# A change to a kernel

A Trainium2 kernel in raw Bass. Each change is traced through the code before it is run; then its result is given, and at the end why.

## The inputs

From the reference program:

~~~python
D_MODEL = 1024
BATCH = 1
SEQ = 4096
DEPTH = 1
CHUNK = 64
HEAD_DIM = 64
A_HEADS = 8
A_LEFT_CHUNKS = 8
A_BAND = (A_LEFT_CHUNKS + 1) * CHUNK
REL_CLIP = 128
B_HEADS = 8
B_KV_HEADS = 2
WINDOW = 128
B_LEFT_CHUNKS = WINDOW // CHUNK - 1
ROPE_THETA = 500000.0
ROT_DIM = HEAD_DIM // 4
D_A = A_HEADS * HEAD_DIM
D_B = B_HEADS * HEAD_DIM
D_BKV = B_KV_HEADS * HEAD_DIM
D_MIX = D_A + D_B
IN_SPLITS = (D_A, D_A, D_A, D_A, D_B, D_BKV, D_BKV, D_B)
D_IN = sum(IN_SPLITS)
PLE_DIM = 256
DN_ALPHA = (2 * DEPTH) ** 0.25
DN_BETA = (8 * DEPTH) ** -0.25
LN_EPS = 1e-5
kernel_name = "hybrid_chunked_relbias_swa_sink_deepnorm"
_drawn_inputs = setup_inputs
def setup_inputs(seed: int = 0) -> dict:
    key = jax.random.key(seed)
    ks = jax.random.split(key, 12)
    f32 = jnp.float32
    x = jax.random.normal(ks[0], (BATCH, SEQ, D_MODEL), f32)
    p = jax.random.normal(ks[1], (DEPTH, BATCH, SEQ, PLE_DIM), f32)
    positions = jnp.broadcast_to(jnp.arange(SEQ, dtype=jnp.int32)[None, :], (BATCH, SEQ))
    col_scales = (1.0, 1.0, DN_BETA, 1.0, 1.0, 1.0, DN_BETA, 1.0)
    col_scale = jnp.concatenate([jnp.full((n,), sc, f32) for n, sc in zip(IN_SPLITS, col_scales)])
    w_in = jax.random.normal(ks[2], (DEPTH, D_MODEL, D_IN), f32) * (D_MODEL ** -0.5) * col_scale
    rel_bias = jax.random.normal(ks[3], (DEPTH, A_HEADS, 2 * REL_CLIP + 1), f32) * 0.1
    sinks = jax.random.normal(ks[4], (DEPTH, B_HEADS), f32) * 0.5
    w_out = jax.random.normal(ks[5], (DEPTH, D_MIX, D_MODEL), f32) * (D_MIX ** -0.5) * DN_BETA
    ln_g = 1.0 + 0.02 * jax.random.normal(ks[6], (DEPTH, D_MODEL), f32)
    ln_b = 0.02 * jax.random.normal(ks[7], (DEPTH, D_MODEL), f32)
    w_ple_proj = jax.random.normal(ks[8], (DEPTH, PLE_DIM, D_MODEL), f32) * (PLE_DIM ** -0.5)
    w_ple_gate = jax.random.normal(ks[9], (DEPTH, D_MODEL, D_MODEL), f32) * (D_MODEL ** -0.5)
    return {"x": x, "p": p, "positions": positions, "w_in": w_in, "rel_bias": rel_bias,
            "sinks": sinks, "w_out": w_out, "ln_g": ln_g, "ln_b": ln_b,
            "w_ple_proj": w_ple_proj, "w_ple_gate": w_ple_gate}
def setup_inputs(seed=0):
    import zlib
    import numpy as np
    out = dict(_drawn_inputs(seed))
    spreads = {}
    factors = {'rel_bias': 22.336, 'sinks': 31.967, 'w_out': 2.887, 'ln_g': 7.508, 'ln_b': 7.858}
    for name, (base, spread) in spreads.items():
        noise = np.random.default_rng([zlib.crc32(name.encode()), seed]).standard_normal(out[name].shape)
        drawn = base * np.exp(spread * noise) if base else spread * noise
        out[name] = __import__('jax').numpy.asarray(drawn.astype(out[name].dtype))
    for name, factor in factors.items():
        out[name] = (out[name] * factor).astype(out[name].dtype)
    return out
~~~

## The kernel

This version passes the check below. Parts that the changes do not touch are left out, as marked.

~~~python
import numpy as np
import concourse.bass as bass
from concourse import mybir
from contextlib import ExitStack
D_MODEL, SEQ, CHUNK, HEAD = 1024, 4096, 64, 64
A_HEADS, A_LEFT, REL_CLIP = 8, 8, 128
B_HEADS, B_KV = 8, 2
THETA, ROT = 500000.0, 16
PLE = 256
LN_EPS = 1e-5
ALPHA = 2.0 ** 0.25
SCALE = HEAD ** -0.5
# ... lines 13 to 26 left out
NT = SEQ // P
# ... lines 28 to 31 left out
PART = NT // PARTS
# ... lines 33 to 35 left out
A_TURN = 2 * NT
# ... lines 37 to 53 left out
def a_unit(turn, i, lag):
    v = i - lag
    if v >= A_TURN or (v < 0 and isinstance(turn, int) and turn == 0):
        return None
    return A_TURN * turn + v, v % A_TURN // NT, v % NT
def build(nc, xT, x, pT, pos, w_in, rel_rev, sinks, w_out, w_gate, w_ple, ln_g, ln_b, rope_const, out):
# ... lines 60 to 62 left out
    with ctx:
        def sem(name):
            return ctx.enter_context(nc.semaphore(name))
# ... lines 66 to 99 left out
        av = sb("av", [P, 2, NT, P], f32r)
# ... lines 101 to 131 left out
        lng, lnb = (sb(n, [P, D_MODEL]) for n in ("lng", "lnb"))
        h = sb("h", [P, 3, D_MODEL])
        stage.close()
        setup = sem("setup")
        ident_ready = sem("ident_ready")
        consts_loaded = sem("consts_loaded")
        setup_stored = sem("setup_stored")
        setup_step = sem("setup_step")
        bias_stored = sem("bias_stored")
        p_over, b_over = sem("p_over"), sem("b_over")
        x_loaded = [sem(f"x_loaded{i}") for i in range(X_RING)]
        x_hi_done, x_split = sem("x_hi_done"), sem("x_split")
        w_loaded = sem("w_loaded")
        w_hi_done, w_split = sem("w_hi_done"), sem("w_split")
        acc_done, acc_free = sem("acc_done"), sem("acc_free")
        unit_act = sem("unit_act")
        unit_stored = [sem(f"unit_stored{i}") for i in range(2)]
        bq_stored = [sem(f"bq_stored{i}") for i in range(2)]
        rope_row, rope_step, rope_done = sem("rope_row"), sem("rope_step"), sem("rope_done")
        trig_loaded = [sem(f"trig_loaded{i}") for i in range(2)]
        first_loaded = [sem(f"first_loaded{i}") for i in range(PARTS)]
        job_loaded = [sem(f"job_loaded{i}") for i in range(2)]
        scores_done, scores_used = sem("scores_done"), sem("scores_used")
        shift_ready, exp_done, recip_ready = sem("shift_ready"), sem("exp_done"), sem("recip_ready")
        normed = [sem(f"normed{i}") for i in range(2)]
        probsT_done, probsT_hi, probsT_split = sem("probsT_done"), sem("probsT_hi"), sem("probsT_split")
        values_done, y_low_ready, y_summed = sem("values_done"), sem("y_low_ready"), sem("y_summed")
        y_gated = sem("y_gated")
        gate_loaded = [sem(f"gate_loaded{i}") for i in range(QSLOTS)]
        y_stored = [sem(f"y_stored{i}") for i in range(QSLOTS)]
        bq_loaded = [sem(f"bq_loaded{i}") for i in range(JB)]
        bk_loaded, bv_loaded = ([sem(f"{n}_loaded{i}") for i in range(2)] for n in ("bk", "bv"))
        bscores_done, bmax_done, bshift_ready = sem("bscores_done"), sem("bmax_done"), sem("bshift_ready")
        bexp_done, bden_step, bnormed = sem("bexp_done"), sem("bden_step"), sem("bnormed")
        bprobsT_done, bprobsT_hi, bprobsT_split = sem("bprobsT_done"), sem("bprobsT_hi"), sem("bprobsT_split")
        bv_done = sem("bv_done")
        bv_ready = sem("bv_ready")
        bvalues_done, by_low_ready, by_summed = sem("bvalues_done"), sem("by_low_ready"), sem("by_summed")
        by_gated = sem("by_gated")
        bgate_loaded = [sem(f"bgate_loaded{i}") for i in range(2)]
        by_stored = [sem(f"by_stored{i}") for i in range(2)]
        cw_loaded = [sem(f"cw_loaded{i}") for i in range(STRIPS)]
        cw_hi_done, cw_split = sem("cw_hi_done"), sem("cw_split")
        ln_loaded = sem("ln_loaded")
        y_loaded, p_loaded = ([sem(f"{n}_loaded{i}") for i in range(2)] for n in ("y", "p"))
        xn_loaded = sem("xn_loaded")
        y_hi_done, y_split = sem("y_hi_done"), sem("y_split")
        p_hi_done, p_split = sem("p_hi_done"), sem("p_split")
        mix_done, h_done = sem("mix_done"), sem("h_done")
        hT_done, hT_hi_done, hT_split = sem("hT_done"), sem("hT_hi_done"), sem("hT_split")
        ple_done, gate_done, sig_done = sem("ple_done"), sem("gate_done"), sem("sig_done")
        ple_gated, h2_done = sem("ple_gated"), sem("h2_done")
        ln_step, normalized, scaled = sem("ln_step"), sem("normalized"), sem("scaled")
        shifted = sem("shifted")
        inverse_done, root_done = sem("inverse_done"), sem("root_done")
        out_stored = [sem(f"out_stored{i}") for i in range(3)]
        def split_after(r, units):
            return range(2 * r, 2 * r + 2) if units == 4 and r < 2 else range(r, r + 1) if units == 8 and r < 4 else ()
        def x_after(r):
            return range(2 * (r - 1), 2 * r + (2 if r == 7 else 0)) if r > 0 else ()
        def wait_head(eng, turn, s, t):
            if isinstance(turn, int) and turn == 0 and s == 0:
                if t % PART == 0:
                    eng.wait_ge(first_loaded[t // PART], 16 * (9 if t == 0 else 7))
            elif t == 0:
                eng.wait_ge(job_loaded[s], 144 * (turn + s))
        block = ctx.enter_context(nc.Block())
        @block.sync
        def _(sp):
            for sm in (*unit_stored, *bq_stored, *y_stored, *by_stored, *out_stored):
                sp.sem_inc(sm, 16)
            def load_panel(col, width):
                sp.dma_start(w_raw[:, :, 0:width],
                             w_in[:, bass.ds(col, width)].rearrange("(k p) n -> p k n", p=P)).then_inc(w_loaded, 16)
            load_panel(COL_QK, PW)
            def store_unit(unit, slot, dst, n=2):
                sp.wait_ge(acc_free, unit + 9)
                src = stage_out[:, slot, 0:n, :]
                if n == 1:
                    src = stage_out[:, slot, 0, :]
                sp.dma_start(dst, src).then_inc(unit_stored[slot], 16)
            def load_x_piece(half, c):
                j, kp = c // 4, c % 4
                sp.wait_ge(x_split, half * X_CHUNKS + max(c - X_RING + 1, 0) + 2)
                sp.dma_start(x_raw[:, c % X_RING, :, :],
                             xT[2 * kp * P:2 * kp * P + 2 * P, half * HALF + j * TB:half * HALF + j * TB + TB]
                             .rearrange("(k p) t -> p k t", p=P)).then_inc(x_loaded[c % X_RING], 16)
            def load_bias(head, s, done):
                for r0, n in ((0, 192), (64, 256)):
                    sp.dma_start(bias[r0:r0 + 64, s, NBW - 256:NBW - 256 + n],
                                 bias_q_d[bass.ds(head * P + r0, 64), 0:n]).then_inc(done, 16)
            def load_job(head, s, piece, done, t0=0, t1=NT):
                cols = slice(t0 * P, t1 * P)
                if piece < 4:
                    dst, c, r0 = ((aq_hi, 0, 0), (aq_hi, 0, HEAD), (aq_lo, 1, 0), (aq_lo, 1, HEAD))[piece]
                    sp.dma_start(dst[r0:r0 + HEAD, s, cols].bitcast(f32), qk_d[c, bass.ds(head * HEAD, HEAD), cols]
                                 ).then_inc(done, 16)
                elif piece < 6:
                    c = piece - 4
                    sp.dma_start(ak[c * HEAD:c * HEAD + HEAD, s, cols].bitcast(f32),
                                 qk_d[c, bass.ds(D_A + head * HEAD, HEAD), cols]).then_inc(done, 16)
                else:
                    sp.dma_start(av[:, s, t0:t1, :].bitcast(f32),
                                 v_d[cols, bass.ds(head, 1), :, :].rearrange("(t p) h c d -> p t (h c d)", p=P)
                                 ).then_inc(done, 16)
            def first_head(part):
                for piece in range(7):
                    load_job(0, 0, piece, first_loaded[part], part * PART, (part + 1) * PART)
# ... lines 240 to 350 left out
            def stage_a(it, load_next):
                for s in range(2):
                    quad0 = 16 * it + 8 * s
                    head = 2 * it + s
                    more = load_next or s == 0
                    for q in range(QUADS):
# ... lines 357 to 361 left out
                        elif more:
                            load_gate(head + 1, q + QSLOTS - QUADS)
                        if q == 0 and more:
                            load_job(head + 1, 1 - s, 4, job_loaded[1 - s])
                            load_job(head + 1, 1 - s, 5, job_loaded[1 - s])
                        if q == 1 and more:
                            load_job(head + 1, 1 - s, 6, job_loaded[1 - s])
                        if q == QUADS - 2 and load_next:
                            sp.wait_ge(scores_used, A_TURN * it + NT * s + NT + 1)
# ... lines 371 to 376 left out
                        if not more:
# ... lines 378 to 383 left out
                            if q == QUADS - 2:
                                sp.wait_ge(scores_used, A_HEADS * NT + 1)
# ... lines 386 to 408 left out
                sp.wait_ge(by_gated, u + 1)
                sp.dma_start(g_b[:, u % 2, :, :], gated_rows(g_d, u)).then_inc(bgate_loaded[u % 2], 16)
            load_bgate(0)
            load_bk(0, 1)
            load_bv(0, 1)
            strips = ([w_out[k * P:k * P + P, :] for k in range(KT)] + [w_gate[k * P:k * P + P, :] for k in range(KT)]
                      + [w_ple[k * P:k * P + P, :] for k in range(2)])
            def load_strip(n):
                sp.dma_start(strip[:, n % STRIPS, :], strips[n]).then_inc(cw_loaded[n % STRIPS], 16)
            def load_tile(t, s):
                sp.dma_start(y_raw[:, s, :, :], y_d[:, bass.ds(t * P, P)].rearrange("(k p) t -> p k t", p=P)
                             ).then_inc(y_loaded[s], 16)
                sp.dma_start(p_raw[:, s, :, :], pT[:, bass.ds(t * P, P)].rearrange("(k p) t -> p k t", p=P)
                             ).then_inc(p_loaded[s], 16)
            def load_x(t):
                sp.dma_start(x_nat[:, :], x[bass.ds(t * P, P), :]).then_inc(xn_loaded, 16)
            def more_strips(n0, count):
                for n in range(n0, n0 + count):
                    sp.wait_ge(cw_split, n - STRIPS + 1)
                    load_strip(n)
            GROUP = 2 * B_UNITS
            strip_steps = [step for step in range(5 * B_ALL // 8, B_ALL) if step % 4 in (1, 2)][:STRIPS]
            for step in range(B_ALL + B_DRAIN - 1):
                group, since = step // GROUP, step % GROUP
                if step % 4 == 3 and group + 1 < 4:
                    sp.wait_ge(bscores_done, step + 1)
                    load_bq(group + 1, since // 4, 0)
                if step % 4 == 0 and 0 < step < 3 * GROUP + 1:
                    load_bq((step - 1) // GROUP + 1, (step - 1) % GROUP // 4, 1)
                if group in (1, 2) and since in (1, 2):
                    load_bk(1, group - 1, (since - 1,))
                if group in (1, 2) and since == 5:
                    sp.wait_ge(bv_done, B_UNITS * group)
                    load_bv(1, group - 1)
                if step in strip_steps:
                    load_strip(strip_steps.index(step))
                u = step - B_DRAIN + 1
                if u == B_ALL - 3:
                    sp.wait_ge(bvalues_done, B_ALL)
                    for stored in by_stored:
                        sp.wait_ge(stored, 16 * (3 * GROUP // 2 + 1))
                    load_tile(0, 0)
                if u == B_ALL - 2:
                    more_strips(STRIPS + DRAIN_LOADS, 2)
                if u >= 0:
                    if u + 1 < B_ALL:
                        load_bgate(u + 1)
                    sp.wait_ge(by_gated, u + 3)
                    sp.dma_start(gated_rows(y_d, u), y_b[:, u % 2, :, :, :].rearrange("p h c q -> p h (c q)")
                                 ).then_inc(by_stored[u % 2], 16)
                n = step - B_ALL + STRIPS
                if STRIPS <= n < STRIPS + DRAIN_LOADS:
                    more_strips(n, 1)
            def store_out(t, slot):
                sp.wait_ge(shifted, t + 1)
                sp.dma_start(out[bass.ds(t * P, P), :], h[:, slot, :]).then_inc(out_stored[slot], 16)
            load_x(0)
            more_strips(STRIPS + DRAIN_LOADS + 2, 1)
            load_tile(1, 1)
            more_strips(STRIPS + DRAIN_LOADS + 3, len(strips) - STRIPS - DRAIN_LOADS - 3)
            sp.wait_ge(by_stored[0], 16 * 33)
            sp.wait_ge(by_stored[1], 16 * 33)
            sp.sem_inc(b_over, 1)
            sp.wait_ge(cw_split, len(strips))
            for dst, src in ((lng, ln_g), (lnb, ln_b)):
                sp.dma_start(dst[:, :], bass.AP(tensor=src.tensor, offset=0, ap=[[0, P], [1, D_MODEL]])
                             ).then_inc(ln_loaded, 16)
            def stage_c(t, i, more):
                if more > 1:
                    sp.wait_ge(p_split, t + 1)
                    load_tile(t + 2, i % 2)
                if more > 0:
                    sp.wait_ge(h_done, t + 1)
                    load_x(t + 1)
                store_out(t, i % 3)
            with sp.Fori(0, 5) as it:
                for i in range(6):
                    stage_c(6 * it + i, i, 2)
            stage_c(30, 0, 1)
            stage_c(31, 1, 0)
            for slot, count in ((0, 11), (1, 11), (2, 10)):
                sp.wait_ge(out_stored[slot], 16 * count + 16)
        @block.gpsimd
        def _(pool):
            pool.memset(ident[:, :], 0.0).then_inc(setup_step, 1)
            pool.wait_ge(setup_step, 1)
            pool.affine_select(out=ident[:, :], in_=ident[:, :], compare_op=ALU.not_equal, fill=1.0, base=0,
                               pattern=[[-1, P]], channel_multiplier=1).then_inc(ident_ready, 1)
            pool.dma_start(rope_c[:, :], rope_const).then_inc(consts_loaded, 16)
            for g in range(SEQ // TB):
                pool.dma_start(work[ROT * g:ROT * g + ROT, 0, :].bitcast(i32),
                               bass.AP(tensor=pos.tensor, offset=TB * g, ap=[[0, ROT], [1, TB]])
                               ).then_inc(consts_loaded, 16)
            pool.dma_start(bias_row[:, 127:384], rel_rev).then_inc(consts_loaded, 16)
            for hd in range(2):
                pool.dma_start(sink_sb[64 * hd:64 * hd + 64, 0, :],
                               bass.AP(tensor=sinks.tensor, offset=4 * hd, ap=[[0, 64], [1, 4]]),
                               ).then_inc(consts_loaded, 16)
            pool.wait_ge(setup, 3)
            for g in range(8):
                for c in range(2):
                    pool.dma_start(trig_d[c, :, TB * g:TB * g + TB], swap[16 * g:16 * g + 16, c, :]
                                   ).then_inc(setup_stored, 16)
            pool.dma_start(bias_d[:, 0:384], bias_row[:, :]).then_inc(setup_stored, 16)
            pool.wait_ge(setup_stored, 16 * 17)
            pool.dma_start(bias_q_d.rearrange("(h q) c -> h q c", q=P),
                           bass.AP(tensor=bias_d.tensor, offset=127, ap=[[384, A_HEADS], [-1, P], [1, 256]])
                           ).then_inc(bias_stored, 16)
            pool.memset(credit[:, 1:2], 0.0).then_inc(by_gated, 2)
            with pool.Fori(0, QUADS * A_HEADS // QSLOTS) as it:
                for s in range(QSLOTS):
                    pool.wait_ge(y_summed, 2 * QSLOTS * it + 2 * s + 4)
                    pool.wait_ge(gate_loaded[s], 16 * it + 16)
                    pool.tensor_tensor(y_a[:, s, :], y_a[:, s, :], g_a[:, s, :], ALU.mult).then_inc(y_gated, 1)
            with pool.Fori(0, 32) as it:
                for s in range(2):
                    pool.wait_ge(by_summed, 2 * it + s + 4)
                    pool.wait_ge(bgate_loaded[s], 16 * it + 16)
                    yb = y_b[:, s, :, :, :].rearrange("p h c q -> p (h c q)")
                    pool.tensor_tensor(yb, yb, g_b[:, s, :, :].rearrange("p h t -> p (h t)"),
                                       ALU.mult).then_inc(by_gated, 1)
            pool.wait_ge(ln_loaded, 32)
            def scale_shift(t, slot):
                pool.wait_ge(normalized, t + 1)
                pool.tensor_tensor(h[:, slot, :], h[:, slot, :], lng[:, :], ALU.mult).then_inc(scaled, 1)
                pool.wait_ge(scaled, t + 1)
                pool.tensor_tensor(h[:, slot, :], h[:, slot, :], lnb[:, :], ALU.add).then_inc(shifted, 1)
            with pool.Fori(0, 10) as it:
# ... lines 537 to 543 stand in the diff
            def split_w(panel, i, slot, width=PW):
                if i == 0:
                    act.wait_ge(w_loaded, 16 * (panel + 1))
                act.activation(w_hi[:, slot, 2 * i:2 * i + 2, 0:width], w_raw[:, 2 * i:2 * i + 2, 0:width],
                               ACT.Copy).then_inc(w_hi_done, 1)
            def split_x(half, c):
                slot = c % X_RING
                in_half = len(range(slot, X_CHUNKS, X_RING))
                act.wait_ge(x_loaded[slot], 16 * (half * in_half + c // X_RING + 1))
                act.activation(x_hi[:, 2 * (c % 4):2 * (c % 4) + 2, (c // 4) * TB:(c // 4) * TB + TB],
                               x_raw[:, slot, :, :], ACT.Copy).then_inc(x_hi_done, 1)
            for i in range(4):
                split_w(0, i, 0)
            for half in range(2):
                base = half * UNITS
                pbase = half * PANELS
                if half == 0:
                    for c in range(X_CHUNKS):
                        split_x(0, c)
                    act.wait_ge(setup, 1)
                    act.activation(swap[:, 1, :], work[:, 1, :], ACT.Sin)
                    act.activation(swap[:, 0, :], work[:, 1, :], ACT.Sin, scale=0.5).then_inc(setup, 1)
                def before(unit, slot):
                    act.wait_ge(acc_done, unit + 1)
                    act.wait_ge(unit_stored[slot], 8 * unit - 8 * slot + 16)
                def split_unit(unit, r):
                    before(unit, r % 2)
                    act.activation(stage_out[:, r % 2, 0, :].bitcast(f32r), psum[:, r % 8, :],
                                   ACT.Copy).then_inc(unit_act, 1)
                def panel(w, slot, units, next_width, unit_fn, last=False):
                    for r in range(units):
                        unit_fn(r)
                        for i in split_after(r, units):
                            if not last or half == 0:
                                split_w(pbase + w + 1, i, 1 - slot, next_width)
                        if last and half == 0:
                            for c in x_after(r):
                                split_x(1, c)
                with act.Fori(0, 2) as it:
                    for s in range(2):
                        def fn(r):
                            split_unit(base + 16 * it + 8 * s + r, r)
                        panel(2 * it + s, s, 8, PW, fn)
                with act.Fori(0, 2) as it:
                    for s in range(2):
                        def fn(r):
                            unit = base + 32 + 16 * it + 8 * s + r
                            act.wait_ge(acc_done, unit + 1)
                            act.wait_ge(acc_free, unit + 7)
                            act.activation(work[:, r % 2, :], psum[:, r % 8, :], ACT.Sigmoid).then_inc(unit_act, 1)
                        panel(4 + 2 * it + s, s, 8, PW, fn)
# ... lines 595 to 644 left out
                unit = a_unit(it, i, 3)
                if unit and unit[2] % 8 not in VECTOR_NORMS:
                    u, s, t = unit
                    n, r = min(BAND, t + 1), t % RING
                    act.wait_ge(recip_ready, u + 1)
                    act.activation(prob[:, r, NBW - n * P:NBW], prob[:, r, NBW - n * P:NBW], ACT.Copy,
                                   scale=a_col(A_RECIP, r)).then_inc(normed[0], 1)
            for i in range(A_TURN):
                a_step(0, i)
            with act.Fori(1, A_HEADS // 2) as it:
                for i in range(A_TURN):
                    a_step(it, i)
            for i in range(A_TURN, A_TURN + A_DRAIN):
                a_step(A_HEADS // 2 - 1, i)
            def b_step(step):
                u = step - 1
                if 0 <= u < B_ALL:
                    act.wait_ge(bshift_ready, u + 1)
                    pair, s, i = b_unit(u)
                    q = u % 4
                    for c in range(4):
                        lo = CHUNK if s == 0 and i == 0 and c == 0 else 0
                        act.activation(prob_b[:, q, c, lo:P], psum[:, u % 2, c * P + lo:c * P + P], ACT.Exp,
                                       bias=small[:, 16 + 4 * q + c:17 + 4 * q + c], scale=SCALE,
                                       accum_out=small[:, 32 + 4 * q + c:33 + 4 * q + c])
                    act.activation(small[:, 48 + 4 * q:52 + 4 * q], small[:, 16 + 4 * q:20 + 4 * q], ACT.Exp,
                                   bias=sink_sb[:, 0, pair:pair + 1], scale=1.0).then_inc(bexp_done, 1)
                u = step - 4
                if 0 <= u < B_ALL:
                    act.wait_ge(bprobsT_done, u + 1)
                    act.activation(ptb_hi[:, u % 4, :, :].rearrange("p c q -> p (c q)"), psum[:, 2 + u % 2, :],
                                   ACT.Copy).then_inc(bprobsT_hi, 1)
                u = step - 4
                if 0 <= u < B_ALL and u % 2 == 0:
                    act.wait_ge(bv_done, u // 2 + 1)
                    act.activation(v_b[:, u // 2 % 4, :, :].rearrange("p c d -> p (c d)"), psum[:, 7, :],
                                   ACT.Copy).then_inc(bv_ready, 1)
                u = step - 7
                if 0 <= u < B_ALL:
                    act.wait_ge(bvalues_done, u + 1)
                    act.wait_ge(by_summed, u + 2)
                    act.activation(yb_low[:, u % 2, :], psum[HEAD:P, 4 + u % 3, :], ACT.Copy).then_inc(by_low_ready, 1)
            strips = ([(wo_hi, k) for k in range(KT)] + [(wg_hi, k) for k in range(KT)] + [(wp_hi, k) for k in range(2)])
            def strip_hi(n):
                dst, k = strips[n]
                act.wait_ge(cw_loaded[n % STRIPS], 16 * (n // STRIPS + 1))
                if n == KT:
                    act.wait_ge(bv_done, B_ALL // 2)
                act.activation(dst[:, k, :], strip[:, n % STRIPS, :], ACT.Copy).then_inc(cw_hi_done, 1)
            for step in range(B_ALL + B_DRAIN):
# ... lines 695 to 708 stand in the diff
                act.wait_ge(hT_done, t + 1)
                act.activation(hT_hi[:, :, :].rearrange("p k t -> p (k t)"),
                               psum[:, 2:4, :].rearrange("p a b -> p (a b)"), ACT.Copy).then_inc(hT_hi_done, 1)
            def sigmoid(t):
                act.wait_ge(gate_done, t + 1)
                act.wait_ge(h2_done, t + 1)
                act.activation(sg[:, :], psum[:, 4:6, :].rearrange("p a b -> p (a b)"), ACT.Sigmoid).then_inc(sig_done, 1)
# ... lines 716 to 730 stand in the diff
                    t = 2 * it + s
                    y_tile_hi(t + 2, s)
                    p_tile_hi(t + 2, s)
                    sigmoid(t)
                    hT_tile_hi(t + 1)
                    root(t)
            sigmoid(30)
            hT_tile_hi(31)
            root(30)
            sigmoid(31)
            root(31)
        @block.vector
        def _(dve):
            dve.memset(credit[:, 2:3], 0.0).then_inc(acc_free, 8)
            dve.memset(credit[:, 3:4], 0.0).then_inc(x_split, 2)
            dve.memset(credit[:, 4:5], 0.0).then_inc(probsT_split, 2)
            dve.memset(credit[:, 5:6], 0.0).then_inc(y_summed, 2)
            dve.memset(credit[:, 6:7], 0.0).then_inc(by_summed, 3)
            for sm in (rope_done, scores_used, h2_done, ple_gated):
                dve.sem_inc(sm, 1)
            dve.memset(trig[:, :, 0, :], 1.0).then_inc(rope_step, 1)
            dve.memset(trig[:, :, 1, :], 0.0).then_inc(rope_step, 1)
            SET0 = 2
            def split_w(panel, i, slot, width=PW):
                dve.wait_ge(w_hi_done, 4 * panel + i + 1)
                dve.tensor_tensor(w_lo[:, slot, 2 * i:2 * i + 2, 0:width], w_raw[:, 2 * i:2 * i + 2, 0:width],
                                  w_hi[:, slot, 2 * i:2 * i + 2, 0:width].bitcast(f32), ALU.subtract).then_inc(w_split, 1)
            step = [0]
            def chain(ins):
                step[0] += 1
                ins.then_inc(ln_step, 1)
                dve.wait_ge(ln_step, step[0])
            def tables():
                dve.wait_ge(consts_loaded, 16 * 12)
                chain(dve.tensor_copy(bias_row[:, 0:127], bias_row[:, 127:128].to_broadcast([A_HEADS, 127])))
                chain(dve.tensor_copy(small[0:A_HEADS, 0:1], bias_row[:, 127:128]))
                chain(dve.tensor_scalar(bias_row[:, :], bias_row[:, :], small[0:A_HEADS, 0:1], 1.0 / SCALE,
                                        ALU.subtract, ALU.mult))
                chain(dve.tensor_scalar(sink_sb[:, 1, :], sink_sb[:, 0, :], -1.0, None, ALU.mult))
                C1, C2 = 6.28125, 0.0019350051879882812
                C3 = 2 * np.pi - C1 - C2
                ang, kk, prod = work[:, 1, :], swap[:, 0, :], swap[:, 1, :]
                chain(dve.tensor_copy(kk, work[:, 0, :].bitcast(i32)))
                chain(dve.tensor_scalar(ang, kk, rope_c[:, 0:1], None, ALU.mult))
                ROUND = 12582912.0
                chain(dve.tensor_scalar(kk, ang, 1.0 / (2 * np.pi), None, ALU.mult))
                chain(dve.tensor_scalar(kk, kk, ROUND, None, ALU.add))
                chain(dve.tensor_scalar(kk, kk, ROUND, None, ALU.subtract))
                for c in (C1, C2, float(C3)):
                    chain(dve.tensor_scalar(prod, kk, c, None, ALU.mult))
# ... lines 781 to 784 left out
                chain(dve.tensor_tensor(swap[:, 0, :], swap[:, 0, :], swap[:, 0, :], ALU.mult))
                chain(dve.tensor_scalar(swap[:, 0, :], swap[:, 0, :], -2.0, 1.0, ALU.mult, ALU.add))
                dve.tensor_scalar(swap[:, 1, :], swap[:, 1, :], rope_c[:, 1:2], None, ALU.mult).then_inc(setup, 1)
# ... lines 788 to 794 left out
            for half in range(2):
# ... lines 796 to 820 left out
                with dve.Fori(0, 2) as it:
                    for s in range(2):
                        def fn(r):
# ... lines 824 to 826 left out
                            dve.tensor_tensor(stage_out[:, r % 2, 0, :], psum[:, r % 8, :], work[:, r % 2, :],
                                              ALU.mult).then_inc(acc_free, 1)
                        panel(4 + 2 * it + s, s, 8, PW, fn)
                def rope_unit(unit, rope, j, tl, slot):
# ... lines 831 to 833 left out
                    dve.tensor_tensor(swap[:, 1, :], row, trig[:, j % 2, 0, :], ALU.mult).then_inc(rope_step, 1)
# ... lines 835 to 837 left out
                    dve.tensor_tensor(swap[:, 0, :], swap[:, 0, :], trig[:, j % 2, 1, :], ALU.mult).then_inc(rope_step, 1)
                    dve.wait_ge(rope_step, SET0 + 3 * rope + 3)
                    dve.tensor_tensor(row, swap[:, 0, :], swap[:, 1, :], ALU.add).then_inc(rope_done, 1)
# ... lines 841 to 865 left out
            def a_step(it, i):
# ... lines 867 to 876 left out
                if unit:
# ... lines 878 to 883 left out
                    dve.tensor_tensor_reduce(
# ... lines 885 to 887 left out
                        scale=1.0, scalar=-3e38, op0=ALU.add, op1=ALU.max,
# ... lines 889 to 895 left out
                if unit:
                    u, s, t = unit
                    dve.wait_ge(scores_used, u + 2)
                    dve.tensor_scalar(a_col(A_SHIFT, t % RING), a_col(A_MAX, t % RING), -SCALE, None,
                                      ALU.mult).then_inc(shift_ready, 1)
                unit = a_unit(it, i, 3)
                if unit and unit[2] % 8 in VECTOR_NORMS:
# ... lines 903 to 905 left out
                    dve.tensor_scalar(prob[:, r, NBW - n * P:NBW], prob[:, r, NBW - n * P:NBW],
                                      a_col(A_RECIP, r), None, ALU.mult).then_inc(normed[1], 1)
                unit = a_unit(it, i, A_DRAIN - 1)
                if unit and unit[2] % 2 == 1:
# ... lines 910 to 912 left out
                    if isinstance(it, int) and it == 0 and t == 1:
# ... lines 914 to 918 left out
                    dve.tensor_tensor(y_a[:, (pr // 2) % QSLOTS, (pr % 2) * 2 * P:(pr % 2 + 1) * 2 * P],
                                      psum[0:HEAD, 6 + pr % 2, 0:2 * P], y_low[:, pr % 2, :], ALU.add).then_inc(y_summed, 1)
# ... lines 921 to 931 left out
            def b_step(step):
# ... lines 933 to 954 left out
                if 0 <= u < B_ALL:
                    dve.wait_ge(bexp_done, u + 1)
                    dve.tensor_tensor(den, den, small[:, 48 + 4 * (u % 4):52 + 4 * (u % 4)], ALU.add).then_inc(bden_step, 1)
                u = step
                if u < B_ALL:
                    dve.wait_ge(bmax_done, u + 1)
                    dve.tensor_scalar(small[:, 16 + 4 * (u % 4):20 + 4 * (u % 4)], small[:, 4 * (u % 4):4 * (u % 4) + 4],
                                      -SCALE, sink_sb[:, 1, pair:pair + 1], ALU.mult, ALU.min).then_inc(bshift_ready, 1)
# ... lines 963 to 967 left out
                if 0 <= u < B_ALL:
                    dve.wait_ge(by_low_ready, u + 1)
                    dve.wait_ge(by_stored[u % 2], 16 * (u // 2 + 1))
                    dve.tensor_tensor(y_b[:, u % 2, :, :, :].rearrange("p h c q -> p c h q"),
                                      psum[0:HEAD, 4 + u % 3, :].rearrange("p (c h q) -> p c h q", c=4, h=2),
                                      yb_low[:, u % 2, :].rearrange("p (c h q) -> p c h q", c=4, h=2),
                                      ALU.add).then_inc(by_summed, 1)
                u = step - 2
                if 0 <= u < B_ALL:
                    dve.wait_ge(bden_step, BDEN0 + 2 * u + 2)
                    dve.tensor_tensor(prob_b[:, u % 4, :, :], prob_b[:, u % 4, :, :],
                                      den.unsqueeze(2).to_broadcast([P, 4, P]), ALU.mult).then_inc(bnormed, 1)
# ... lines 980 to 1000 left out
            def residual(t, slot, stored):
# ... lines 1002 to 1005 left out
                dve.scalar_tensor_tensor(h[:, slot, :], x_nat[:, :], ALPHA32,
                                         psum[:, 0:2, :].rearrange("p a b -> p (a b)"), ALU.mult, ALU.add
                                         ).then_inc(h_done, 1)
# ... lines 1009 to 1014 left out
            def layer_norm(t, slot):
                hs = h[:, slot, :]
                dve.wait_ge(ple_done, t + 1)
                dve.wait_ge(sig_done, t + 2)
                dve.tensor_tensor(sg[:, :], sg[:, :], psum[:, 6:8, :].rearrange("p a b -> p (a b)"),
                                  ALU.mult).then_inc(ple_gated, 1)
                dve.wait_ge(ple_gated, t + 2)
                dve.tensor_tensor(hs, hs, sg[:, :], ALU.add).then_inc(h2_done, 1)
                dve.wait_ge(h2_done, t + 2)
                dve.bn_stats(small[:, 0:6], hs[:, 0:512]).then_inc(ln_step, 1)
                dve.bn_stats(small[:, 6:12], hs[:, 512:1024]).then_inc(ln_step, 1)
                dve.wait_ge(ln_step, LN0 + LN_STEPS * t + 2)
                dve.memset(credit[:, 7:8], 0.0)
                dve.bn_aggr(small[:, 12:14], small[:, 0:12]).then_inc(ln_step, 1)
                dve.wait_ge(ln_step, LN0 + LN_STEPS * t + 3)
                var, inv, root, tmp = (small[:, c:c + 1] for c in (13, 14, 15, 16))
                dve.tensor_scalar(var, var, LN_EPS, None, ALU.add).then_inc(ln_step, 1)
                dve.wait_ge(ln_step, LN0 + LN_STEPS * t + 4)
                dve.reciprocal(inv, var).then_inc(inverse_done, 1)
                dve.wait_ge(root_done, t + 1)
                dve.tensor_tensor(tmp, root, root, ALU.mult).then_inc(ln_step, 1)
                dve.wait_ge(ln_step, LN0 + LN_STEPS * t + 5)
                dve.tensor_tensor(tmp, tmp, var, ALU.mult).then_inc(ln_step, 1)
                dve.wait_ge(ln_step, LN0 + LN_STEPS * t + 6)
                dve.tensor_scalar(tmp, tmp, -0.5, 1.5, ALU.mult, ALU.add).then_inc(ln_step, 1)
                dve.wait_ge(ln_step, LN0 + LN_STEPS * t + 7)
                dve.tensor_tensor(tmp, tmp, root, ALU.mult).then_inc(ln_step, 1)
                dve.wait_ge(ln_step, LN0 + LN_STEPS * t + 8)
                dve.tensor_scalar(hs, hs, small[:, 12:13], tmp, ALU.subtract, ALU.mult).then_inc(normalized, 1)
            dve.wait_ge(by_summed, B_ALL + 3)
            y_tile_lo(0, 0)
            for n in range(DRAIN_STRIPS, 14):
                strip_lo(n)
            dve.wait_ge(cw_split, 14)
            residual(0, 0, None)
            y_tile_lo(1, 1)
            for n in range(14, len(strips)):
                strip_lo(n)
            p_tile_lo(0, 0)
            p_tile_lo(1, 1)
            dve.wait_ge(cw_split, len(strips))
            hT_tile_lo(0)
            def c_step(t, i, s, stored):
                y_tile_lo(t + 2, s)
                p_tile_lo(t + 2, s)
                residual(t + 1, (i + 1) % 3, stored)
                hT_tile_lo(t + 1)
                layer_norm(t, i % 3)
            with dve.Fori(0, 5) as it:
                for i in range(6):
                    c_step(6 * it + i, i, i % 2, 16 * (2 * it + (i + 1) // 3))
            residual(31, 1, 16 * 10)
# ... lines 1067 to 1072 stand in the diff
                return pe.matmul(dst, lhs, rhs, start=start, stop=stop)
            for half in range(2):
                base = half * UNITS
                pbase = half * PANELS
                def unit(number, bank, slot, c, j):
                    pe.wait_ge(acc_free, number + 1)
                    for k in range(KT):
                        wh, wl = (w[:, slot, k, c * P:c * P + P] for w in (w_hi, w_lo))
                        xh, xl = (t[:, k, j * TB:j * TB + TB] for t in (x_hi, x_lo))
                        mm(psum[:, bank, :], wh, xh, k == 0, False)
                        mm(psum[:, bank, :], wh, xl, False, False)
                        last = mm(psum[:, bank, :], wl, xh, False, k == KT - 1)
                    last.then_inc(acc_done, 1)
                with pe.Fori(0, 5) as it:
                    for s in range(2):
                        pe.wait_ge(w_split, 4 * (pbase + 2 * it + s + 1))
                        for r in range(8):
                            if s == 0 and r % 2 == 0:
                                pe.wait_ge(x_split, 16 * half + 4 * (r // 2 + 1) + 2)
                            unit(base + 16 * it + 8 * s + r, r, s, r % 2, r // 2)
                for w in range(2):
                    pe.wait_ge(w_split, 4 * (pbase + 11 + w))
                    for r in range(4):
                        unit(base + 80 + 4 * w + r, 4 * w + r, w, 0, r)
                for w in range(2):
                    pe.wait_ge(w_split, 4 * (pbase + 13 + w))
                    for r in range(8):
                        pe.wait_ge(acc_free, base + 88 + 8 * w + r + 1)
                        for tt in range(2):
                            tok = (2 * r + tt) * P
                            dst = psum[:, r, tt * PW:tt * PW + PW]
                            for k in range(KT):
                                xh, xl = (t[:, k, tok:tok + P] for t in (x_hi, x_lo))
                                wh, wl = (t[:, w, k, :] for t in (w_hi, w_lo))
                                mm(dst, xh, wh, k == 0, False)
                                mm(dst, xh, wl, False, False)
                                last = mm(dst, xl, wh, False, k == KT - 1)
                        last.then_inc(acc_done, 1)
            pe.wait_ge(ident_ready, 1)
            def a_scores(u, s, t):
                n = min(BAND, t + 1)
                w = n * P // 2
                k0 = (t + 1 - n) * P
                pe.wait_ge(scores_used, u + 1)
                for q in (aq_hi, aq_lo):
                    for a in range(2):
                        last = mm(psum[:, a, 0:w], q[:, s, t * P:t * P + P], ak[:, s, k0 + a * w:k0 + a * w + w],
                                  q is aq_hi, q is aq_lo)
                last.then_inc(scores_done, 1)
            def a_transpose(u, t, done, count):
                n = min(BAND, t + 1)
                e = t % 2
                pe.wait_ge(done, count)
# ... lines 1126 to 1228 left out
            def mix(t, split0=None):
                pe.wait_ge(y_split, t + 1)
                if split0 is None:
                    pe.wait_ge(h_done, t)
# ... lines 1233 to 1241 left out
            def transpose_h(t, slot):
                pe.wait_ge(h_done, t + 1)
# ... lines 1244 to 1300 left out
~~~

## The check

Each version is built for the chip and then run in the instruction-level simulator with its race detector on. The run must end, and the outputs must be finite and agree with the reference within bounds. A version can fail by a data race, a semaphore race, a deadlock, NaN or inf, wrong values, a read of memory that it has not written, or a refusal by the build. The simulator fills memory that was never written with NaN and refuses most reads of bytes that still belong to an earlier tile.

## Change 1, to the kernel above

~~~diff
--- before.py
+++ after.py
@@ -537,7 +537,6 @@
                 for i in range(3):
                     scale_shift(3 * it + i, i)
             scale_shift(30, 0)
-            scale_shift(31, 1)
         @block.scalar
         def _(act):
             act.sem_inc(sig_done, 1)
@@ -695,14 +694,14 @@
                 b_step(step)
                 if B_ALL <= step < B_ALL + DRAIN_STRIPS:
                     strip_hi(step - B_ALL)
-            def y_tile_hi(t, s):
-                act.wait_ge(y_loaded[s], 16 * (t // 2 + 1) if isinstance(t, int) else 8 * (t - s) + 16)
-                if not isinstance(t, int) or t > 0:
+            def y_tile_hi(t, s, first=False):
+                act.wait_ge(y_loaded[s], 8 * (t - s) + 16)
+                if not first:
                     act.wait_ge(mix_done, t)
                 act.activation(y_hi[:, :, :], y_raw[:, s, :, :], ACT.Copy).then_inc(y_hi_done, 1)
-            def p_tile_hi(t, s):
-                act.wait_ge(p_loaded[s], 16 * (t // 2 + 1) if isinstance(t, int) else 8 * (t - s) + 16)
-                if not isinstance(t, int):
+            def p_tile_hi(t, s, first=False):
+                act.wait_ge(p_loaded[s], 8 * (t - s) + 16)
+                if not first:
                     act.wait_ge(ple_done, t - 1)
                 act.activation(p_hi[:, s, :, :], p_raw[:, s, :, :], ACT.Copy).then_inc(p_hi_done, 1)
             def hT_tile_hi(t):
@@ -716,15 +715,15 @@
             def root(t):
                 act.wait_ge(inverse_done, t + 1)
                 act.activation(small[:, 15:16], small[:, 14:15], ACT.Sqrt).then_inc(root_done, 1)
-            y_tile_hi(0, 0)
+            y_tile_hi(0, 0, True)
             for n in range(DRAIN_STRIPS, 14):
                 strip_hi(n)
             y_tile_hi(1, 1)
             for n in range(14, len(strips)):
                 strip_hi(n)
             act.wait_ge(b_over, 1)
-            p_tile_hi(0, 0)
-            p_tile_hi(1, 1)
+            p_tile_hi(0, 0, True)
+            p_tile_hi(1, 1, True)
             hT_tile_hi(0)
             with act.Fori(0, 15) as it:
                 for s in range(2):
@@ -1067,6 +1066,11 @@
             hT_tile_lo(31)
             layer_norm(30, 0)
             layer_norm(31, 1)
+            dve.wait_ge(ln_loaded, 32)
+            dve.wait_ge(normalized, NT)
+            dve.tensor_tensor(h[:, 1, :], h[:, 1, :], lng[:, :], ALU.mult).then_inc(scaled, 1)
+            dve.wait_ge(scaled, NT)
+            dve.tensor_tensor(h[:, 1, :], h[:, 1, :], lnb[:, :], ALU.add).then_inc(shifted, 1)
         @block.tensor
         def _(pe):
             def mm(dst, lhs, rhs, start, stop):
~~~

### Trace

1. The diff, in order.
   - Pool loses `scale_shift(31, 1)`, which touched `normalized`, `scaled`, `shifted` and `h[:, 1, :]`.
   - ACT's `y_tile_hi` drops the int branch from its `y_loaded` count, and a `first` flag now decides whether `mix_done` is awaited.
   - `p_tile_hi` gets the same treatment for `p_loaded` and `ple_done`.
   - The calls become `y_tile_hi(0, 0, True)`, `p_tile_hi(0, 0, True)` and `p_tile_hi(1, 1, True)`.
   - DVE gains a wait on `ln_loaded` and one on `normalized`, a multiply that increments `scaled`, a wait on `scaled`, and an add that increments `shifted`. All of it works on `h[:, 1, :]`, `lng` and `lnb`.

2. ACT counts for y. Old t=0, s=0: `16 * (0 // 2 + 1)` = 16. New: `8 * (0 - 0) + 16` = 16. Old t=1, s=1: 16. New: 8·0+16 = 16. In the loop `t + 2` is built from the `act.Fori` variable, so it already took the second form. At it=0, s=0, t=2 it gives 32. At it=14, s=1, t=31 it gives 8·30+16 = 256, the sixteenth load of slot 1. The counts are unchanged.

3. ACT waits for y. Before, t=0 skipped `mix_done`, while t=1 and all loop tiles waited for `mix_done` ≥ t. Now only the call with `True` skips it, which is t=0, and `y_tile_hi(1, 1)` still waits for 1. This is the same set of waits.

4. ACT for p. Int tiles 0 and 1 skipped `ple_done`, and both calls now pass `True`. Loop tiles wait for `ple_done` ≥ t−1 as before: t=2 waits for 1, t=31 for 30. The load counts are 16 for both first tiles in old and new form. The second and third hunks build the same instructions.

5. Operands of the new DVE code. `h`, `lng` and `lnb` are `[P, D_MODEL]` slices in SBUF and start at the same partition. A two-input `tensor_tensor` with `ALU.mult` or `ALU.add` is a legal VectorE form. The DMAs that write `lng` and `lnb` increment `ln_loaded` twice by 16, and `dve.wait_ge(ln_loaded, 32)` covers both.

6. Does the multiply read a finished normalisation? `layer_norm(31, 1)` ends with `.then_inc(normalized, 1)`. Only DVE increments `normalized`, 32 times in all, so `dve.wait_ge(normalized, NT)` with NT=32 means that the last one completed. The Trainium skill's VectorE page warns that the per-op DRAIN does not make a same-engine read-after-write safe; here a semaphore does.

7. Does the DVE add wait for its own multiply? Pool contributes at most 31 to `scaled` (10 trips of 3, plus tile 30), and DVE contributes 1. `dve.wait_ge(scaled, NT)` asks for 32, the total of all increments. It can only pass once every multiply is finished, DVE's own included. That wait is sound.

8. Does Pool's own wait stay sound? `scale_shift(30, 0)` issues its multiply with `.then_inc(scaled, 1)` and then `pool.wait_ge(scaled, t + 1)`, that is ≥ 31. Before the change only Pool raised `scaled`, so 31 meant that Pool's multiply 30 had completed. Now DVE raises it too. The question is whether DVE's increment is ordered after Pool's thirty-first.

9. Search for that order. Before its multiply DVE waits for `ln_loaded` (SP's DMAs) and `normalized` (DVE itself). Inside `layer_norm(31, 1)` it waits for `ple_done`, `sig_done`, `ple_gated`, `h2_done`, `ln_step` and `root_done`. The printed increments of these come from ACT and DVE; `ple_done`'s producer is in left-out lines. By its name and its place beside `gate_done` it is a matmul count, and nothing printed makes it depend on Pool's `scaled`.

10. The one path that reaches Pool is the reuse of `h`. `residual(31, 1, 16 * 10)` takes a store count for slot 1, whose earlier tiles are 1, 4, …, 28, ten in all. Its wait line is left out; ten stores would at most cover tile 28. Store 28 follows `shifted` ≥ 29, so Pool is known to have finished tile 28 and nothing later. Tiles 29 and 30 live in slots 2 and 0, which no later residual reuses.

11. By hand: let Pool have finished 30 multiplies, with multiply 30 still running on `h[:, 0, :]`. DVE has meanwhile published `normalized` = 32 and completed its multiply on `h[:, 1, :]`. `scaled` = 30 + 1 = 31. Pool's wait for 31 passes on DVE's increment, and Pool's add on slot 0 may start while the multiply of the same bytes is unfinished. The Trainium skill's GPSIMD page says that completion of an instruction does not hold back the next Pool instruction, so the wait was the guard. Two different increments can meet one wait.

12. `shifted` has the same defect. SP's `store_out(30, 0)` does `sp.wait_ge(shifted, t + 1)`, ≥ 31. DVE's add increments `shifted` once `scaled` is 32, which proves Pool's multiply 30 but not its add 30. With Pool at 30, DVE's increment makes 31, and SP may store slot 0 before add 30 has landed. DVE's two additions work on slot 1, so they do not overlap Pool's bytes.

13. Could the run hang? `store_out(31, 1)` needs `shifted` ≥ 32: 31 from Pool and 1 from DVE. The final `out_stored` counts of 11, 11 and 10 stores are unchanged. No cycle appears.

14. Could timing hide it? Tile 30's scaling starts at `normalized` = 31, while DVE still has all of `layer_norm(31, 1)` ahead, so Pool would often win and values may come out right. The check's detector looks at ordering, and no wait orders the two increments.

15. Weighing: the ACT hunks are neutral, and DVE's own data path is guarded. The certain fault is that `scaled` and `shifted` now have two unordered incrementing engines against the waits for 31 in Pool and SP. The data races on slot 0 follow from it and are only possible on some schedules. The forecast is a semaphore race report, first at `scaled`.

Verdict before the run: it fails with a semaphore race (chance of passing: 5 in 100).

### Result

The version failed with a semaphore race.

~~~text
SemaphoreRace: DVE (I-9677) increments semaphore 218:scaled from 31 to 32 and is not ordered after Pool (I-2177)'s wait for it >= 31, which can be met by Pool (I-2175) (incremented it to 31) and also by this update: on hardware the wait may pass after either.
~~~

## Trying a fix

Steps 8 and 11 found this: DVE's `scaled` increment, 31 to 32, against Pool's wait for 31; step 12 found its twin on `shifted`. DVE must follow Pool's thirty-first increment of each. Waiting for `shifted` at `NT - 1` before DVE's multiply supplies both, since Pool's last add follows its wait.

~~~diff
--- before.py
+++ after.py
@@ -1069,4 +1069,5 @@
             dve.wait_ge(ln_loaded, 32)
             dve.wait_ge(normalized, NT)
+            dve.wait_ge(shifted, NT - 1)
             dve.tensor_tensor(h[:, 1, :], h[:, 1, :], lng[:, :], ALU.mult).then_inc(scaled, 1)
             dve.wait_ge(scaled, NT)
~~~

Pool alone can bring `shifted` to 31, and its last add comes after its wait for `scaled` at 31. Both DVE increments therefore follow every increment that the waits for 31 in Pool and SP count. The new wait cannot close a cycle: Pool's tile 30 needs `normalized` at 31, which `layer_norm(30, 0)` has already supplied. The store counts are unchanged. The remaining risk is a second fault in lines left out. Chance of passing: 95 in 100.

The patched version passed the check.

The run confirms that with the added wait the check reports no race and no deadlock; the patched version was not run on a chip. The patch cures the fault. It also puts DVE's last multiply after Pool's add 30, which the rule does not ask for: a wait for `scaled` at `NT - 1` before the multiply and one for `shifted` at `NT - 1` before the add would order the two increments without that (not run).

## Why change 1 failed

For a wait for at least a count, an uncounted increment is safe when it is ordered after the wait, or after the increments that the wait counted; this comes from the rules of the race detector. Before the change Pool alone raised `scaled` and `shifted`, so 31 could only mean its own work.

A chip could be harmed (not run). If DVE's add raised `shifted` before Pool's add 30 did, SP could store slot 0 before that add had landed. For Pool's own wait the Trainium skill's GPSIMD page shows no harm here: the stale read it describes is of partitions that a different core wrote, and Pool's multiply and add cover the same partitions of `h[:, 0, :]`.

The trace in hindsight. The forecast was right. Steps 8, 9 and 11 decided it. The message settles the doubt in step 9: the two are unordered. Step 10 leans on `residual`'s left-out wait lines, and step 9 on the unprinted producer of `ple_done`.

Step 12 named a second fault on `shifted`. No message reports it; the wait in the patched version orders both increments, so no run tested it alone. The count in step 7 and the ACT counts in steps 2 and 4 hold.

Step 10 is wrong that the reuse of `h` is the one path to Pool and that nothing after tile 28 is known. SP issues `load_x(31)` after `store_out(29, 2)` has waited for `shifted` ≥ 30, and `residual(31, ...)` reads that `x_nat` (its wait is likely among the left-out lines), so Pool's tile 29 is finished too. Multiply 30 stays unordered, so step 11's count stands.

Step 11 goes too far in taking the GPSIMD page as showing that the add can overtake the multiply of the same bytes: that page's hazard is between different cores, and here each core rereads its own partitions.

To carry over. When an instruction that increments a counting semaphore moves to another engine, check every remaining wait on that count, not just the moved one. If a wait does not count the new engine's increment but can also be met by it, and that increment is ordered neither after the wait nor after the increments that the wait counted, that wait no longer proves the work it stood for.
